# A change to a kernel

A Trainium2 kernel in raw Bass. Each change is traced through the code before it is run; then its result is given, and at the end why.

## The inputs

From the reference program:

~~~python
D_MODEL = 1024
BATCH = 1
SEQ = 512
DEPTH = 2
DEC_BATCH = 8
DEC_SEQ = 16
PAST_LEN = 256
CHUNK = 64
D_PLE = 256
D_FF = 2816
N_EVEN = (DEPTH + 1) // 2
N_ODD = DEPTH // 2
H_A = 4
DK_A = 128
DV_A = 128
CONV_A = 4
QKV_A = H_A * (2 * DK_A + DV_A)
H_B = 4
DK_B = 128
DV_B = 128
CONV_C = 3
MIX_EVEN = H_A * DV_A + H_B * DV_B
EPS = 1e-6
kernel_name = "hybrid_gdn_mlstm_shortconv_stream_step"
_drawn_inputs = setup_inputs
def setup_inputs(seed: int = 0) -> dict:
    key = jax.random.key(seed)
    ks = jax.random.split(key, 32)
    nrm = lambda k, s, sc: jax.random.normal(k, s, jnp.float32) * sc
    dt = jnp.exp(jax.random.uniform(ks[20], (N_EVEN, H_A), jnp.float32, np.log(1e-3), np.log(1e-1)))
    return {
        "x_prompt": nrm(ks[0], (BATCH, SEQ, D_MODEL), 1.0),
        "x_sample": nrm(ks[1], (DEC_BATCH, DEC_SEQ, D_MODEL), 1.0),
        "state_gdn_conv": nrm(ks[2], (N_EVEN, DEC_BATCH, CONV_A - 1, QKV_A), 1.0),
        "state_gdn_S": nrm(ks[3], (N_EVEN, DEC_BATCH, H_A, DK_A, DV_A), 0.1),
        "state_mlstm_C": nrm(ks[4], (N_EVEN, DEC_BATCH, H_B, DK_B, DV_B), 0.1),
        "state_mlstm_n": nrm(ks[5], (N_EVEN, DEC_BATCH, H_B, DK_B), 0.1),
        "state_mlstm_m": nrm(ks[6], (N_EVEN, DEC_BATCH, H_B), 1.0),
        "state_conv": nrm(ks[7], (N_ODD, DEC_BATCH, CONV_C - 1, D_MODEL), 1.0),
        "p_prompt": nrm(ks[8], (DEPTH, BATCH, SEQ, D_PLE), 1.0),
        "p_sample": nrm(ks[9], (DEPTH, DEC_BATCH, DEC_SEQ, D_PLE), 1.0),
        "norm_g": 1.0 + nrm(ks[10], (DEPTH, 4, D_MODEL), 0.02),
        "final_norm": 1.0 + nrm(ks[11], (D_MODEL,), 0.02),
        "ffn_w_gu": nrm(ks[12], (DEPTH, 2, D_MODEL, 2 * D_FF), D_MODEL ** -0.5),
        "ffn_w_d": nrm(ks[13], (DEPTH, 2, D_FF, D_MODEL), D_FF ** -0.5),
        "w_ple": nrm(ks[14], (DEPTH, D_PLE, D_MODEL), D_PLE ** -0.5),
        "w_ple_gate": nrm(ks[15], (DEPTH, D_MODEL, D_MODEL), D_MODEL ** -0.5),
        "w_in_even": nrm(ks[16], (N_EVEN, D_MODEL, sum(_even_split_sizes())), D_MODEL ** -0.5),
        "gdn_conv_w": nrm(ks[17], (N_EVEN, CONV_A, QKV_A), CONV_A ** -0.5),
        "gdn_a_log": jnp.log(jax.random.uniform(ks[18], (N_EVEN, H_A), jnp.float32, 1.0, 16.0)),
        "gdn_dt_bias": dt + jnp.log(-jnp.expm1(-dt)),
        "gdn_norm_w": 1.0 + nrm(ks[19], (N_EVEN, DV_A), 0.02),
        "mlstm_b_i": nrm(ks[21], (N_EVEN, H_B), 0.1),
        "mlstm_b_f": jnp.linspace(3.0, 6.0, H_B, dtype=jnp.float32)[None, :] + nrm(ks[22], (N_EVEN, H_B), 0.1),
        "mlstm_norm_w": 1.0 + nrm(ks[23], (N_EVEN, H_B * DV_B), 0.02),
        "w_out_even": nrm(ks[24], (N_EVEN, MIX_EVEN, D_MODEL), MIX_EVEN ** -0.5),
        "w_in_odd": nrm(ks[25], (N_ODD, D_MODEL, 3 * D_MODEL), D_MODEL ** -0.5),
        "conv_c_w": nrm(ks[26], (N_ODD, CONV_C, D_MODEL), CONV_C ** -0.5),
        "w_out_odd": nrm(ks[27], (N_ODD, D_MODEL, D_MODEL), D_MODEL ** -0.5),
    }
def setup_inputs(seed=0):
    import zlib
    import numpy as np
    out = dict(_drawn_inputs(seed))
    spreads = {}
    factors = {'final_norm': 2.824, 'gdn_norm_w': 6.08, 'mlstm_b_i': 4.322, 'mlstm_norm_w': 6.622}
    for name, (base, spread) in spreads.items():
        noise = np.random.default_rng([zlib.crc32(name.encode()), seed]).standard_normal(out[name].shape)
        drawn = base * np.exp(spread * noise) if base else spread * noise
        out[name] = __import__('jax').numpy.asarray(drawn.astype(out[name].dtype))
    for name, factor in factors.items():
        out[name] = (out[name] * factor).astype(out[name].dtype)
    return out
~~~

## The kernel

This version passes the check below. Parts that the changes do not touch are left out, as marked.

~~~python
import concourse.bass as bass
from concourse import mybir
from contextlib import ExitStack
def stream_step(nc, ins, outs):
    fp32 = mybir.dt.float32
    fp32r = mybir.dt.float32r
    ALU = mybir.AluOpType
    ACT = mybir.ActivationFunctionType
    P = 128
    BATCH, SEQ, D = ins["x_prompt"].shape
    DECB, DECT, _ = ins["x_sample"].shape
    DEPTH = ins["norm_g"].shape[0]
    DFF = ins["ffn_w_d"].shape[2]
    DPLE = ins["w_ple"].shape[1]
    HA, DK = ins["state_gdn_S"].shape[2:4]
    HB = ins["state_mlstm_C"].shape[2]
    assert BATCH == 1 and DECB * DECT == P and SEQ % P == 0 and HA == HB == 4 and DK == P
    T = SEQ + P
    HT = T // 2
    NTILE = T // P
# ... lines 21 to 28 left out
    LVL = 7
    LVLS = 4
    MW = P + 1
    ctx = ExitStack()
    with ctx:
# ... lines 34 to 66 left out
        xstage = at("xstage", [P, NTILE, D], B0)
# ... lines 68 to 70 left out
        ystage = at("ystage", [P, NTILE, D], XH0)
# ... lines 72 to 75 left out
        pstage = at("pstage", [P, NTILE, DPLE], B0 + 22 * PIECE)
# ... lines 77 to 130 left out
        level = sb("level", [P, LVL, P])
        C0 = place[0] - 4 * LVL * P
# ... lines 133 to 165 left out
        def heads(i):
            return bank(i).rearrange("p (h t) -> p h t", h=HA)
# ... lines 168 to 194 left out
        def W(i):
            return W9[:, i, 0:HA * P].rearrange("p (h t) -> p h t", h=HA)
        def state_products(h):
            return bank(2 + h // 2).rearrange("p (h w t) -> p h w t", h=2, w=2)[:, h % 2]
        def flat(i):
# ... lines 200 to 206 stand in the diff
        hi_ready = sem("hi_ready")
        lo_ready = sem("lo_ready")
        job_done = sem("job_done")
        slot_free = [sem(f"slot_free{i}") for i in range(4)]
        xg_hi = sem("xg_hi")
# ... lines 212 to 299 left out
        TAIL = [(0, 3), (3, NTILE)]
        ident_ready = sem("ident_ready")
        vec_loaded = sem("vec_loaded")
        core = {k: sem("core_" + k) for k in (
            "bcast",
            "prod", "expin", "c0", "x0", "xt0",
            "gam", "eg",
            "kk", "np", "tr", "ktr",
            "kend", "ctl", "x6", "xr",
            "m1", "d2", "d", "ks",
            "m1c", "rtok", "utok",
# ... lines 311 to 372 left out
        def hidden_taus(s, i, c0, c1):
            p, first = s["prod"], [e for e, _ in s["rounds"]]
# ... lines 375 to 390 left out
        def even_tile(s, q):
            return q in [e for e, _ in s["rounds"]]
        def round_of(s, q):
            return [q in r for r in s["rounds"]].index(True)
        def load_stage():
            nonlocal prod
            s = dict(kind="load", x=[], pads=[], prod=0, tau=0)
            for o in range(KD):
                s["x"].append(job("xT"))
                if o % 2:
                    if o == 1:
                        s["vec"] = job("vec")
                    s["pads"] += [job("pad") for _ in range(1 if o == 1 else 2)]
# ... lines 404 to 408 left out
        def ffn_stage(i, f, first_pair):
# ... lines 410 to 412 left out
            for part, cnt in enumerate(PARTS):
# ... lines 414 to 442 left out
                for o in range(KD):
                    blk((dn, o * P, j0 * P), cnt, "down")
                    if last and f == 1 and o == 1:
                        s["pT"] = [job("pT") for _ in range(KP)]
# ... lines 447 to 463 left out
        s = dict(kind="even_in", n0=len(blocks), prod=prod - 1, pos=[], l2=[], side=side(prod - 1))
# ... lines 465 to 472 left out
        for q in range(3):
            for h in range(HB):
                blk((w_in, bcol[q] + h * P), KD, "plain")
                s["pos"].append([8, 12, 20][q] + h)
                if q * HB + h >= HN_LAG:
                    s["l2"].append(job("hn"))
# ... lines 479 to 483 left out
        stages[-1]["pads"] = [job("pad") for _ in range((3 - len(jobs)) % 4)]
# ... lines 485 to 557 left out
        for kind, _ in jobs:
# ... lines 559 to 587 left out
        for kind, n in units:
# ... lines 589 to 602 left out
            for g, group in enumerate(slots):
                uses = [last_use[c] for c in group if last_use[c] is not None]
                hi_user[kind, n, g] = [(k, max(v for k_, v in uses if k_ == k)) for k in sorted({k for k, _ in uses})]
# ... lines 606 to 639 left out
        def next_unit(n, by):
            at_ = units.index(("block", n)) + by
# ... lines 642 to 653 left out
            if s["kind"] == "gu":
                act0 += s["count"]
            elif s["kind"] == "ple":
                act0 += KD
        class Tally:
            def __init__(self, engine):
                self.engine, self.counts = engine, {}
            def __call__(self, _, s):
                self.counts[s.name] = self.counts.get(s.name, 0) + 1
                self.engine.wait_ge(s, self.counts[s.name])
        block = ctx.enter_context(nc.Block())
        @block.sync
        def _(sp):
            def free_spot(kind, n):
                for k, m in raw_user[kind, n]:
                    if k == "block":
                        sp.wait_ge(lo_ready, m + 1)
# ... lines 671 to 676 left out
            def load_pair(p):
# ... lines 678 to 689 left out
                rows = w.rearrange("(k two p) c -> two p k c", two=2, p=P)
# ... lines 691 to 700 left out
            def load_x(half):
                z = slice(half * D // 2, (half + 1) * D // 2)
                sp.dma_start(xstage[:, 0:NTILE - 1, z], xp[:, :, z]).then_inc(in_loaded[5 * half], 16)
                sp.dma_start(xstage[:, NTILE - 1, z], xd[:, z]).then_inc(in_loaded[5 * half], 16)
# ... lines 705 to 718 left out
            for s in stages:
# ... lines 720 to 725 left out
                elif s["kind"] in ("down", "ple", "odd_in", "even_in"):
                    count = {"down": KD, "ple": 2 * KD, "odd_in": 3 * KD, "even_in": 2 * NA + 1}[s["kind"]]
                    for n in range(max(ahead, s["n0"]), s["n0"] + count):
# ... lines 729 to 733 left out
                        if "p_layer" in s and n == s["n0"] + 3:
                            sp.wait_ge(prod_done, 7 * len([p for p in units[:units.index(("block", n))] if p[0] == "pair"]))
                            i = s["p_layer"]
                            sp.dma_start(pstage[:, 0:NTILE - 1, :], ins["p_prompt"][i, 0].rearrange("(t p) d -> p t d", p=P)).then_inc(p_loaded, 16)
                            sp.dma_start(pstage[:, NTILE - 1, :], ins["p_sample"][i].rearrange("b t d -> (b t) d")).then_inc(p_loaded, 16)
# ... lines 739 to 746 left out
                elif s["kind"] == "core":
# ... lines 748 to 761 left out
                    sp.wait_ge(ml_dve, len(ML_DVE) * (NTILE - 1))
# ... lines 763 to 767 left out
                    sp.wait_ge(core["up"], NTILE - 1)
# ... lines 769 to 778 left out
            for t in range(NTILE):
                if t < NTILE - 1:
# ... lines 781 to 783 left out
                dst = outs["y_p"][0][t * P:(t + 1) * P, :] if t < NTILE - 1 else outs["y_s"].rearrange("b t d -> (b t) d")
                sp.dma_start(dst, ystage[:, t, :]).then_inc(out_stored, 16)
            sp.wait_ge(out_stored, (2 + 2 + 2 + HA + HB + 2 + 2 + NTILE) * 16)
        @block.gpsimd
        def _(pool):
# ... lines 789 to 808 left out
            def levels():
                step(pool.memset(level[:], 1.0))
                for l in range(LVL):
# ... lines 812 to 818 left out
            def low(n, kt):
                slot = raw_pos["block", n]
                pool.wait_ge(hi_ready, n + 1)
                pool.tensor_tensor(ring(wlo, n), raw[:, slot, 0:kt, :], ring(whi, n).bitcast(fp32),
                                   ALU.subtract).then_inc(lo_ready, 1)
            n = 2
            pool.wait_ge(lo_ready, 2)
            while n < NB:
# ... lines 827 to 829 left out
                if blocks[n][0][0] is None:
# ... lines 831 to 833 left out
                    pool.tensor_tensor(quad, wg[:].rearrange("p k (q c) -> p k q c", q=4), quadh,
                                       ALU.subtract).then_inc(lo_ready, 1)
# ... lines 836 to 840 left out
        def _(pe):
# ... lines 842 to 902 left out
            def mm_down(p, s, first):
# ... lines 904 to 910 left out
                def ts(which, c):
                    return lambda i: hidden_taus(s, i, c, c + 1)[which][:, 0]
# ... lines 913 to 976 left out
            def y_job(s, q):
                pe.wait_ge(y_in, q + 1)
                tposes(s["y"][q], [(t // 4, t % 4 * P, yg[:, q, t * P:(t + 1) * P]) for t in range(NTILE)])
            def unused_products(out, count):
                for _ in range(count):
# ... lines 982 to 1028 left out
                y_part(7, 1)
                sums_part(1)
            def spread(b, rows, first_row, t):
                for h in range(HA):
                    c = first_row + h
# ... lines 1034 to 1041 stand in the diff
                spread(0, R1, 0, t)
                spread(1, R1, 32, t)
                pe.transpose(bank(4)[:, 0:P], R1[:, tile(t)], ident[:]).then_inc(core["bcast"], 1)
            def z_fill(s, filled, count):
                xh_, xl_ = s["side"]
# ... lines 1047 to 1062 left out
            def delta_tile(s, filled, t):
                L = LVL
                q, k = qkv[:, 0:HA, tile(t)], qkv[:, HA:2 * HA, tile(t)]
                li, l2 = (LVL - 1) * t, (LVL - 2) * t
# ... lines 1067 to 1070 left out
                per_head(4, lambda h: k[:, h], lambda h: W(0)[:, h]).then_inc(core["kk"], 1)
                if t:
                    pe.wait_ge(core["up"], t)
                per_head(3, lambda h: k[:, h], lambda h: q[:, h]).then_inc(core["np"], 1)
                mlstm_part(t, "gates")
                z_fill(s, filled, 6)
# ... lines 1077 to 1087 stand in the diff
                        for h in range(HA):
                            last = pe.transpose(bank(3)[:, h * P:(h + 1) * P], k[:, h], ident[:])
                        last.then_inc(core["ktr"], 1)
                        z_fill(s, filled, 6)
# ... lines 1092 to 1107 stand in the diff
                pe.wait_ge(z_out, 4 * t + 3)
                for h in range(HA):
                    last = pe.transpose(bank(4)[:, h * P:(h + 1) * P], W(6)[:, h], ident[:])
                last.then_inc(core["rt"], 1)
                z_fill(s, filled, 6)
                pe.wait_ge(core["rtok"], t + 1)
                per_head(3, lambda h: W(7)[:, h], lambda h: W(8)[:, h]).then_inc(core["u"], 1)
# ... lines 1115 to 1119 left out
                per_head(3, lambda h: W(3)[:, h], lambda h: W(1)[:, h]).then_inc(core["o"], 1)
# ... lines 1121 to 1144 left out
            def sample_tile():
                t, w = NTILE - 1, DECT
                L = LVLS
                q, k = qkv[:, 0:HA, tile(t)], qkv[:, HA:2 * HA, tile(t)]
                li, l2 = (LVL - 1) * t, (LVL - 2) * t
                pe.wait_ge(core["prod"], t + 1)
                per_head(4, lambda h: k[:, h], lambda h: W(0)[:, h]).then_inc(core["kk"], 1)
                pe.wait_ge(z_out, 4 * t)
                per_head(5, lambda h: k[:, h], lambda h: q[:, h]).then_inc(core["np"], 1)
# ... lines 1154 to 1162 left out
                    last = pe.transpose(bank(4)[:, h * P:(h + 1) * P], W(7)[:, h], ident[:])
                last.then_inc(core["tr"], 1)
                unused_products(bank(6)[:, 0:P], 5)
                for l in range(1, L):
                    pe.wait_ge(core["ctl"], li + l)
# ... lines 1168 to 1188 stand in the diff
                        both = qkv[:, h:h + HA + 1:HA, SEQ + b * w:SEQ + (b + 1) * w]
                        if b % 2 == 0:
                            unused_products(bank(0)[:, 0:P], 1)
                        last = pe.matmul(state_products(h)[:, :, b * w:(b + 1) * w], sg[:, h, b, :], both, start=True, stop=True)
                last.then_inc(core["ks"], 1)
# ... lines 1194 to 1203 left out
                per_head(4, lambda h: W(7)[:, h], lambda h: W(8)[:, h]).then_inc(core["u"], 1)
# ... lines 1205 to 1207 left out
                per_head(0, lambda h: W(1)[:, h], lambda h: W(5)[:, h]).then_inc(core["o"], 1)
# ... lines 1209 to 1265 left out
            def sample_num(h):
                w = DECT
                q = qkv[:, 8:8 + HB, tile(NTILE - 1)]
# ... lines 1269 to 1279 left out
            def sample_part(part):
                t = NTILE - 1
# ... lines 1282 to 1292 left out
                elif part == "qk":
                    pe.wait_ge(ms_dve, MS_DVE.index("gates") + 1)
                    last = per_head(6, lambda h: k[:, h], lambda h: q[:, h])
# ... lines 1296 to 1310 left out
                else:
                    pe.wait_ge(z_out, 4 * (NTILE - 1))
# ... lines 1313 to 1315 left out
            def mlstm_part(t, part):
# ... lines 1317 to 1336 left out
                elif part == "qk":
                    last = per_head(6, lambda h: k[:, h], lambda h: q[:, h])
# ... lines 1339 to 1366 left out
            for s in stages:
                kind = s["kind"]
                if kind == "load":
                    def x_job(q):
                        if q % (KD // 2) == 0:
                            pe.wait_ge(in_loaded[5 * (q // (KD // 2))], 2 * 16)
                        tposes(s["x"][q], [(t // 4, t % 4 * P, xstage[:, t, q * P:(q + 1) * P]) for t in range(NTILE)])
# ... lines 1374 to 1412 left out
                elif kind == "down":
                    if s.get("split"):
# ... lines 1415 to 1417 left out
                    for o in range(2 if s.get("split") else 0, KD):
# ... lines 1419 to 1426 left out
                        if o == 1 and "pT" in s:
                            pe.wait_ge(p_loaded, 32 * (s["layer"] + 1))
                            for q, j in enumerate(s["pT"]):
                                tposes(j, [(t // 4, t % 4 * P, pstage[:, t, q * P:(q + 1) * P]) for t in range(NTILE)])
                elif kind == "even_in":
# ... lines 1432 to 1440 left out
                    for b in range(NA):
                        mm(n + NA + 1 + b, *s["side"])
                        if b >= HN_LAG:
                            q = b - HN_LAG
                            pe.wait_ge(hn_sq, s["hn0"] + q + 1)
                            sum_job(s["l2"][q], [sq, ut][q % 2])
                elif kind == "core":
# ... lines 1448 to 1450 left out
                    for t in range(NTILE - 1):
# ... lines 1452 to 1481 left out
        def _(act):
# ... lines 1483 to 1489 left out
            def prep(n):
# ... lines 1491 to 1493 left out
                if blocks[n][0][0] is None:
                    act.wait_ge(in_loaded[4], 2 * 16)
                    act.copy(ring(whi, n).rearrange("p k (q c) -> p k q c", q=4)[:, :, :, 0:4],
                             wg[:].rearrange("p k (q c) -> p k q c", q=4)).then_inc(hi_ready, 1)
                else:
                    act.copy(ring(whi, n), raw[:, raw_pos["block", n], 0:kt, :]).then_inc(hi_ready, 1)
            def prep_pair(p, g):
# ... lines 1501 to 1505 left out
                act.copy(group_ring(whi, p, g), group_raw(p, g)).then_inc(pair_hi, 1)
            def prep_next(n, by):
                unit = next_unit(n, by)
# ... lines 1509 to 1512 left out
                elif next_unit(n, by - 1)[0] == "block":
# ... lines 1514 to 1524 left out
            def tau_round(t, i):
                act.wait_ge(tau_ready, KH * t + i + 1)
                act.copy(tau_hi[:, i], tau_row[:, i]).then_inc(tau_high, 1)
# ... lines 1528 to 1540 left out
            def y_copy(s, q):
                j = s["y"][q]
                act.wait_ge(job_done, done_at(j))
                own(act.copy(ystage[:, 0:4, q * P:(q + 1) * P], ps[j % 4][:, 0, :].rearrange("p (t c) -> p t c", c=P)).then_inc(act_own, 1), act_own)
                own(act.copy(ystage[:, 4, q * P:(q + 1) * P], ps[j % 4][:, 1, 0:P]).then_inc(y_copied, 1), y_copied)
                act.sem_inc(slot_free[j % 4], 1)
            def tail(s):
# ... lines 1548 to 1558 left out
                def y_part(unit, q, part):
# ... lines 1560 to 1562 left out
                    own(act.copy(ystage[:, a:b, q * P:(q + 1) * P],
# ... lines 1564 to 1586 left out
                act.activation(ystage[:, NTILE - 1, :], ystage[:, NTILE - 1, :], ACT.Copy, scale=gcol[:, NTILE - 1:NTILE]).then_inc(y_act, 1)
# ... lines 1588 to 1602 left out
            def mlstm_part(t, part):
# ... lines 1604 to 1613 left out
                elif part == "vt":
                    last = act.copy(V8[:, 5, :].rearrange("p (h c) -> p h c", h=HB)[:, :, 0:P], heads(6))
# ... lines 1616 to 1622 left out
            for s in stages:
                kind = s["kind"]
                if kind == "load":
# ... lines 1626 to 1636 left out
                    for q, j in enumerate(s["x"]):
                        act.wait_ge(job_done, done_at(j))
                        own(act.copy(x[:, q, 0:SEQ], ps[j % 4][:, 0, :]).then_inc(act_own, 1), act_own)
# ... lines 1640 to 1653 left out
                    def first_out(n, out):
                        j = block_job[n]
                        act.wait_ge(job_done, done_at(j))
                        act.copy(halves(out[:]), ps[j % 4][:, :, 0:HT]).then_inc(slot_free[j % 4], 1)
# ... lines 1658 to 1662 left out
                elif kind == "gu":
                    p0, count, n0 = s["p0"], s["count"], s["n0"]
                    def copy_part(p, at_, out, src):
                        act.wait_ge(prod_done, 7 * p + at_)
                        act.copy(out, src).then_inc(pair_copied, 1)
# ... lines 1668 to 1670 left out
                    def high(q):
                        act.wait_ge(hid_ready, s["act_h"] + q + 1)
                        if even_tile(s, q):
                            act.copy(hidden_taus(s, round_of(s, q), 2, 3)[2][:, 0], hf[:, HT:T]).then_inc(h_kept, 1)
                            act.copy(other(s["prod"])[0][:, q, 0:HT], hf[:, 0:HT]).then_inc(hid_high, 1)
                        else:
                            act.copy(other(s["prod"])[0][:, q, :], hf[:]).then_inc(hid_high, 1)
                    def taus_high(i):
                        act.wait_ge(h_tau_rows, s["tau0"] + i + 1)
                        for c0, c1 in tau_pieces(s, i):
                            high_, _, row = hidden_taus(s, i, c0, c1)
                            last = act.copy(high_, row)
# ... lines 1683 to 1739 left out
                    for q in range(s["plain"], count):
# ... lines 1741 to 1763 left out
                        if q - 2 in [e for e, _ in s["rounds"]]:
# ... lines 1765 to 1803 left out
                elif kind == "even_in":
# ... lines 1805 to 1834 left out
                    for b in range(NA):
                        q = b - HN_LAG
                        if q >= 0:
                            if q == 0:
                                act.wait_ge(conv_out, NA)
                            head_squares(s, q, s["l2"], qkv[:, q, :])
                        if b >= 2:
                            prep_next(n + NA + 1 + b, 2)
                        if q >= 0:
                            head_root(s, q, s["l2"][q], 1.0)
                elif kind == "core":
                    z0 = s["z0"]
                    def z_copy(half):
# ... lines 1848 to 1853 left out
                        act.copy(z_at(Z_ORDER[i], c), bank([5, 5, 4, 5][half % 4])[:, 0:HT].rearrange("p (i j) -> p i j", i=4)).then_inc(z_out, 1)
                        if c:
                            act.sem_inc(slot_free[j % 4], 1)
                    for t in range(NTILE - 1):
                        L = LVL
                        li, l2 = (LVL - 1) * t, (LVL - 2) * t
                        prep(z0 + [2, 3, 5, 7][t])
                        act.wait_ge(core["expin"], t + 1)
                        act.activation(W(1), W(1), ACT.Exp).then_inc(core["gam"], 1)
                        act.activation(W(2), heads(1), ACT.Exp)
# ... lines 1864 to 1871 stand in the diff
                                z_copy(4 * t + 1)
                            if l == 4 and t:
                                prep(z0 + [4, 6, 8][t - 1])
                        z_copy(4 * t + 2)
                        act.wait_ge(core["rt"], t + 1)
                        act.copy(W(8), heads(4)).then_inc(core["rtok"], 1)
                        act.wait_ge(core["u"], t + 1)
                        act.copy(W(1), heads(3)).then_inc(core["utok"], 1)
                        z_copy(4 * t + 3)
                    t = NTILE - 1
                    li = (LVL - 1) * t
# ... lines 1883 to 1905 left out
                    for h in range(HA):
                        own(act.activation(W(1)[:, h], heads(1)[:, h], ACT.Relu, scale=-1.0, bias=gcols[:, h:h + 1]).then_inc(act_own, 1), act_own)
                    act.activation(W(1), W(1), ACT.Exp, scale=-1.0).then_inc(core["gam"], 1)
                    act.activation(W(2), heads(1), ACT.Exp)
# ... lines 1910 to 1916 stand in the diff
                    act.wait_ge(ms_pe, MS_PE.index("qin") + 1)
                    act.activation(VS(1), heads(7), ACT.Exp).then_inc(ms_act, 1)
                    for q in range(2 * HA):
                        if q % HA == 0:
                            act.wait_ge(z_scaled, 4 * (NTILE - 1) if q else 10)
# ... lines 1922 to 1925 left out
                    act.copy(W(8), heads(4)).then_inc(core["rtok"], 1)
# ... lines 1927 to 1929 left out
                    act.copy(VS(5), heads(6)).then_inc(ms_act, 1)
# ... lines 1931 to 1933 left out
                    act.copy(W(1), heads(4)).then_inc(core["utok"], 1)
                    act.wait_ge(ms_pe, MS_PE.index("kt") + 1)
                    act.copy(VS(6), heads(6)).then_inc(ms_act, 1)
# ... lines 1937 to 1949 left out
                    def o_cast(q):
                        if q % HA == 0:
                            act.wait_ge(o_gated, q + HA)
                        act.copy(hh[:, q, :], qkv[:, 16 + q, :]).then_inc(o_high, 1)
# ... lines 1954 to 1957 left out
                    act.copy(nout[0:HB, 0:P], bank(0)[0:HB, P:2 * P]).then_inc(states_done, 1)
                    act.copy(nout[0:DECB, P:], bank(1)[0:DECB, :]).then_inc(states_done, 1)
                    for q in range(HA, 2 * HA):
                        o_cast(q)
                elif kind == "ple":
# ... lines 1963 to 1978 left out
                    for at_, (what, o) in enumerate(s["order"]):
# ... lines 1980 to 1982 left out
                        if what == "emb":
                            j = block_job[n]
                            act.wait_ge(job_done, done_at(j))
                            own(act.copy(halves(sig[:, o, :]), ps[j % 4][:, :, 0:HT]).then_inc(emb_copied, 1), emb_copied)
# ... lines 1987 to 2012 left out
        def _(dve):
# ... lines 2014 to 2024 left out
            def pair_low(p, g):
                dve.wait_ge(pair_hi, group_at(p, g))
                dve.tensor_tensor(group_ring(wlo, p, g), group_raw(p, g), group_ring(whi, p, g).bitcast(fp32),
                                  ALU.subtract).then_inc(pair_lo, 1)
            def sums_13(p):
# ... lines 2030 to 2034 left out
                dve.tensor_tensor(wsum[:, 1:3, 0:kt], up[:, :, 0, 0:kt], up[:, 0, 1, 0:kt].unsqueeze(1).to_broadcast([P, 2, kt, P]),
                                  ALU.subtract if is_down(p) else ALU.add).then_inc(dve_own, 1)
                own.counts[dve_own.name] = own.counts.get(dve_own.name, 0) + 1
                return own.counts[dve_own.name]
# ... lines 2039 to 2042 left out
            def sums_4(p):
                dve.wait_ge(sums_ready, 2 * p + 1)
                if is_down(p):
                    m = strassen_tiles(p)
                    dve.tensor_tensor(quarter(p, 1)[:, 0:m], quarter(p, 3)[:, 0:m], wsum[:, 0, 0:m], ALU.subtract).then_inc(sums_ready, 1)
                else:
                    dve.tensor_tensor(quarter(p, 1), wsum[:, 0], quarter(p, 3), ALU.add).then_inc(sums_ready, 1)
            def tau_sums(t, i, g):
# ... lines 2051 to 2054 left out
                o1(dve.scalar_tensor_tensor(out[:, 2], x[:, 2 * i + 1, HT:T], vec1[:, go:go + 1], back, ALU.mult, ALU.subtract))
                o1(dve.scalar_tensor_tensor(out[:, 1], even, vec1[:, ge:ge + 1], back, ALU.mult, ALU.subtract))
                o1(dve.scalar_tensor_tensor(out[:, 0], even, vneg[:, ge:ge + 1], out[:, 2], ALU.mult, ALU.subtract))
                own(dve.scalar_tensor_tensor(out[:, 3], odd, vneg[:, go:go + 1], out[:, 0], ALU.mult, ALU.subtract).then_inc(tau_ready, 1), tau_ready)
# ... lines 2059 to 2063 left out
            def tau_rest(t, i):
                dve.wait_ge(tau_high, KH * t + i + 1)
                own(dve.tensor_tensor(tau_lo[:, i], tau_row[:, i], tau_hi[:, i].bitcast(fp32), ALU.subtract).then_inc(tau_low, 1), tau_low)
            def next_pair(n, by):
                unit = next_unit(n, by)
                return unit[1] if unit is not None and unit[0] == "pair" and next_unit(n, by - 1)[0] == "block" else None
            def pair_ahead(n):
                for by, step in ((2, 0), (1, 1)):
                    p = next_pair(n, by)
# ... lines 2073 to 2081 left out
            def x_low(p, j, g):
                dve.wait_ge(xg_hi, 8 * p + j + 1)
                high, low = side(p)
                own(dve.scalar_tensor_tensor(low[:, j, :], x[:, j, :], vec1[:, g + j:g + j + 1], high[:, j, :].bitcast(fp32),
                                             ALU.mult, ALU.subtract).then_inc(xg_ready, 1), xg_ready)
# ... lines 2087 to 2171 left out
            def masked(l, li):
                own(dve.tensor_tensor(W(1), W(4), over_heads(level[:, l, :]), ALU.mult).then_inc(core["ctl"], 1), core["ctl"])
            def delta_head(t):
# ... lines 2175 to 2178 left out
                for h in range(HA):
                    sm = core["expin"] if h == HA - 1 else dve_own
                    own(dve.tensor_scalar(W(1)[:, h], heads(1)[:, h], gcols[:, h:h + 1], 0.0, ALU.subtract, ALU.min).then_inc(sm, 1), sm)
# ... lines 2182 to 2191 left out
                own(dve.tensor_tensor(W(7), over_heads(ident[:]), W(7), ALU.subtract).then_inc(core["xt0"], 1), core["xt0"])
                own(dve.transpose(flat(6), flat(7)).then_inc(core["x0"], 1), core["x0"])
                dve.wait_ge(core["np"], t + 1)
                mul(W(5), heads(3), W(1))
                masked(1, 0)
                dve.wait_ge(core["eg"], t + 1)
# ... lines 2198 to 2212 stand in the diff
            def delta_tile(t):
                z = slice(t * P, (t + 1) * P)
                q, v = qkv[:, 0:HA, z], qkv[:, 16:16 + HA, z]
                delta_head(t)
                mul(W(0), W(0), W(2))
                mlstm_part(t, "gates")
                for l in range(1, LVL):
                    delta_level(t, l, LVL)
                    if l == 2:
                        mul(q, q, W(2))
                    for part in {1: ["qk"], 2: ["q"]}.get(l, []):
# ... lines 2224 to 2230 left out
                own(dve.tensor_tensor(W(6), v, heads(3), ALU.subtract).then_inc(core["rT"], 1), core["rT"])
                mlstm_part(t, "out")
                mlstm_part(t, "up0")
                if t < NTILE - 2:
# ... lines 2235 to 2240 left out
            def sample_tile():
                t = NTILE - 1
# ... lines 2243 to 2246 left out
                L = LVLS
                li, l2 = (LVL - 1) * t, (LVL - 2) * t
# ... lines 2249 to 2260 left out
                own(dve.tensor_tensor(W(7), W(4), over_heads(level[:, 0, :]), ALU.mult).then_inc(core["c0"], 1), core["c0"])
                masked(1, li)
                dve.wait_ge(core["tr"], 1)
                own(dve.tensor_tensor(W(6), over_heads(ident[:]), heads(4), ALU.subtract).then_inc(core["x0"], 1), core["x0"])
                dve.wait_ge(core["eg"], t + 1)
# ... lines 2266 to 2286 stand in the diff
                mul(k, W(0), W(2))
# ... lines 2288 to 2294 stand in the diff
                mul(VS(0), VS(0), incl[:, 1, :].unsqueeze(1).to_broadcast([P, HB, P]))
                dve.wait_ge(ms_pe, MS_PE.index("qk") + 1)
                ms(dve.scalar_tensor_tensor(VS(3), heads(6), scale, VS(0), ALU.mult, ALU.mult))
                dve.wait_ge(ms_act, MS_ACT.index("qin") + 1)
# ... lines 2299 to 2309 left out
                for h in range(HA):
                    sm = core["rT"] if h == HA - 1 else dve_own
                    own(dve.tensor_tensor(W(6)[:, h], v[:, h], state_products(h)[:, 1], ALU.subtract).then_inc(sm, 1), sm)
# ... lines 2313 to 2349 left out
                def low(q_):
                    dve.wait_ge(o_high, q_ + 1)
                    own(dve.tensor_tensor(hl[:, q_, :], qkv[:, 16 + q_, :], hh[:, q_, :].bitcast(fp32), ALU.subtract).then_inc(h_ready, 1), h_ready)
# ... lines 2353 to 2373 left out
                own.counts[ms_dve.name] += 1
# ... lines 2375 to 2427 left out
            for s in stages:
                kind = s["kind"]
                if kind == "load":
# ... lines 2431 to 2436 left out
                    def low(n):
                        slot = raw_pos["block", n]
                        dve.wait_ge(hi_ready, n + 1)
                        dve.tensor_tensor(ring(wlo, n), raw[:, slot, 0:KD, :], ring(whi, n).bitcast(fp32),
                                          ALU.subtract).then_inc(lo_ready, 1)
# ... lines 2442 to 2471 left out
                elif kind == "gu":
# ... lines 2473 to 2491 left out
                    def hidden_low(q):
# ... lines 2493 to 2497 left out
                        own(dve.tensor_tensor(low[:, q, w], hf[:, w], high[:, q, w].bitcast(fp32), ALU.subtract).then_inc(h_ready, 1), h_ready)
                    def tau_rows(q):
# ... lines 2500 to 2503 left out
                        if even_tile(s, q):
                            o1(dve.tensor_tensor(row[1], hf[:, 0:HT], hf[:, HT:T], ALU.subtract))
                            return
                        o1(dve.tensor_tensor(row[0], hf[:, HT:T], row[1], ALU.subtract))
                        dve.wait_ge(h_kept, s["tau0"] + i + 1)
                        o1(dve.scalar_tensor_tensor(row[2], hf[:, HT:T], -1.0, row[2], ALU.mult, ALU.subtract))
                        own(dve.tensor_tensor(row[3], hf[:, 0:HT], row[0], ALU.subtract).then_inc(h_tau_rows, 1), h_tau_rows)
                    def taus_low(i):
                        dve.wait_ge(h_tau_high, s["tau0"] + i + 1)
                        for c0, c1 in tau_pieces(s, i):
                            high_, low_, row = hidden_taus(s, i, c0, c1)
                            last = dve.tensor_tensor(low_, row, high_.bitcast(fp32), ALU.subtract)
# ... lines 2516 to 2523 left out
                    def down_x(p, o, which):
                        j, out = pair_job[p][1 - which], [gt, ut][which]
# ... lines 2526 to 2604 left out
                    for q in range(s["plain"], count):
# ... lines 2606 to 2638 left out
                        if q - 3 in [e for e, _ in s["rounds"]]:
# ... lines 2640 to 2677 left out
                elif kind == "down":
                    for o in range(KD):
# ... lines 2680 to 2700 left out
                        if "pT" in s and 0 < o <= KP:
                            for q, j in [(o - 1, s["pT"][o - 1])]:
                                done(j)
                                for c, z in ((0, slice(0, SEQ)), (1, slice(SEQ, T))):
# ... lines 2705 to 2708 left out
                                    own(dve.tensor_tensor(low[:, PH + q, z], ps[j % 4][:, c, 0:w], high[:, PH + q, z].bitcast(fp32),
                                                          ALU.subtract).then_inc(sm, 1), sm)
                                free(j)
                elif kind == "even_in":
# ... lines 2713 to 2771 left out
                    def decay_rows():
# ... lines 2773 to 2778 left out
                        for dst, row, end in zip(seg(R1[64:68, :]), seg(R(hf_)), seg(R(hf_), True)):
                            o1(dve.tensor_tensor(dst, end.to_broadcast(row.shape), row, ALU.subtract))
                    def forget_rows():
                        dve.wait_ge(row_act, 2)
                        o1(dve.scalar_tensor_tensor(R(fg_), R(hi_), -1.0, R(ct_), ALU.mult, ALU.subtract))
# ... lines 2784 to 2789 left out
                    def maximum_rows():
# ... lines 2791 to 2795 left out
                        o1(dve.tensor_tensor(R2[0:4, :], R(sq_), R(ct_), ALU.subtract))
                        for dst, row, m_ in zip(seg(R2[32:36, :]), seg(R2[0:4, :]), (minr[:, 0:NP], minr[:, NP:NSEG])):
                            o1(dve.tensor_tensor(dst, row, m_.unsqueeze(2).to_broadcast(row.shape), ALU.add))
                    def key_rows():
                        o1(dve.tensor_scalar(R2[64:68, :], R(ct_), -1.0, None, ALU.mult))
                        o1(dve.tensor_tensor(R(hf_), R(ig_), R(sq_), ALU.subtract))
# ... lines 2802 to 2817 left out
                elif kind == "core":
                    dve.wait_ge(out_stored, 4 * 16)
                    for t in range(NTILE - 1):
# ... lines 2821 to 2861 left out
                elif kind == "odd_in":
# ... lines 2863 to 2890 left out
                    for b in range(KD):
# ... lines 2892 to 2906 left out
                        own(dve.tensor_tensor(low[:, b, :], hf[:], high[:, b, :].bitcast(fp32), ALU.subtract).then_inc(h_ready, 1), h_ready)
def kernel(**inputs):
# ... lines 2909 to 2913 left out
    for name, value in inputs.items():
        a = np.ascontiguousarray(value)
        arrays["in_" + name] = a
        ins[name] = nc.dram_tensor("in_" + name, a.shape, mybir.dt.from_np(a.dtype), kind="ExternalInput").ap()
    xp, xs = arrays["in_x_prompt"].shape, arrays["in_x_sample"].shape
    conv, S, C = (arrays["in_state_" + k].shape for k in ("gdn_conv", "gdn_S", "mlstm_C"))
# ... lines 2920 to 2928 left out
~~~

## The check

Each version is built for the chip and then run in the instruction-level simulator with its race detector on. The run must end, and the outputs must be finite and agree with the reference within bounds. A version can fail by a data race, a semaphore race, a deadlock, NaN or inf, wrong values, a read of memory that it has not written, or a refusal by the build. The simulator fills memory that was never written with NaN and refuses most reads of bytes that still belong to an earlier tile.

## Change 1, to the kernel above

~~~diff
--- before.py
+++ after.py
@@ -200,7 +200,17 @@
             return W9[:, i, 0:HA * P]
         def quad_level(l):
             return 2 << l <= 32
-        D2_PROMPT = (NTILE - 1) * sum(not quad_level(l) for l in range(1, LVL - 1))
+        TWO = [range(0, HA // 2), range(HA // 2, HA)]
+        D2_PROMPT = 2 * (NTILE - 1) * sum(not quad_level(l) for l in range(1, LVL - 1))
+        def half_at(t, l, g):
+            return 2 * ((LVL - 1) * t + l - 1) + g + 1
+        def x6_at(t, l, g):
+            return 2 * ((LVL - 2) * t + l - 1) + g + 1
+        def sample_at(l):
+            return 2 * (LVL - 1) * (NTILE - 1) + l
+        X6_PROMPT = 2 * (LVL - 2) * (NTILE - 1)
+        def two(v, g):
+            return v[:, TWO[g].start:TWO[g].stop]
         def V(i):
             return V8[:, i, 0:HA * P].rearrange("p (h t) -> p h t", h=HA)
         raw_loaded = [sem(f"raw_loaded{i}") for i in range(4)]
@@ -1034,8 +1044,8 @@
                     last = pe.matmul(bank(b)[:, h * P:(h + 1) * P], ident[:, c:c + 1].to_broadcast([P, P]), rows[:, tile(t)],
                                      start=True, stop=True)
                 return last
-            def per_head(b, lhsT, rhs, N=P):
-                for h in range(HA):
+            def per_head(b, lhsT, rhs, N=P, which=range(HA)):
+                for h in which:
                     last = pe.matmul(bank(b)[:, h * P:(h + 1) * P], lhsT(h), rhs(h), start=True, stop=True)
                 return last
             def token_rows(t):
@@ -1077,11 +1087,12 @@
                 for l in range(1, L):
                     z_fill(s, filled, Z_M1[l])
                     pe.wait_ge(core["ctl"], li + l)
-                    if l == 1:
-                        pe.wait_ge(core["x0"], t + 1)
-                    else:
-                        pe.wait_ge(core["x6"], l2 + l - 1)
-                    per_head(0, lambda h: W(1)[:, h], lambda h: W(6)[:, h]).then_inc(core["m1"], 1)
+                    for g in range(2):
+                        if l == 1:
+                            pe.wait_ge(core["x0"], t + 1)
+                        else:
+                            pe.wait_ge(core["x6"], x6_at(t, l - 1, g))
+                        per_head(0, lambda h: W(1)[:, h], lambda h: W(6)[:, h], which=TWO[g]).then_inc(core["m1"], 1)
                     if l == 1:
                         pe.wait_ge(core["xt0"], t + 1)
                         pe.wait_ge(core["eg"], t + 1)
@@ -1092,16 +1103,17 @@
                     for part in {1: ["qin"], 2: ["floor"], 3: ["kin"], 4: ["kt"], 5: ["den"], 6: ["up0"]}[l]:
                         mlstm_part(t, part)
                     z_fill(s, filled, Z_D[l])
-                    pe.wait_ge(core["m1c"], li + l)
-                    if l > 1:
-                        pe.wait_ge(core["xr"], li + l - 1)
-                    if l < L - 1 and not quad_level(l):
-                        per_head(2, lambda h: W(7)[:, h], lambda h: W(8)[:, h]).then_inc(core["d2"], 1)
-                    per_head(1, lambda h: W(8)[:, h], lambda h: W(7)[:, h]).then_inc(core["d"], 1)
+                    for g in range(2):
+                        pe.wait_ge(core["m1c"], half_at(t, l, g))
+                        if l > 1:
+                            pe.wait_ge(core["xr"], half_at(t, l - 1, g))
+                        if l < L - 1 and not quad_level(l):
+                            per_head(2, lambda h: W(7)[:, h], lambda h: W(8)[:, h], which=TWO[g]).then_inc(core["d2"], 1)
+                        per_head(1, lambda h: W(8)[:, h], lambda h: W(7)[:, h], which=TWO[g]).then_inc(core["d"], 1)
                     for part in {1: ["qk"], 2: ["vt"], 4: ["num"]}.get(l, []):
                         mlstm_part(t, part)
                 z_fill(s, filled, 7)
-                pe.wait_ge(core["xr"], li + L - 1)
+                pe.wait_ge(core["xr"], half_at(t, L - 1, 1))
                 per_head(3, lambda h: pS[:, h], lambda h: W(0)[:, h]).then_inc(core["ks"], 1)
                 z_fill(s, filled, 7)
                 pe.wait_ge(core["rT"], t + 1)
@@ -1168,21 +1180,21 @@
                     if l == 1:
                         pe.wait_ge(core["x0"], t + 1)
                     else:
-                        pe.wait_ge(core["x6"], l2 + l - 1)
+                        pe.wait_ge(core["x6"], X6_PROMPT + l - 1)
                     per_head(0, lambda h: W(1)[:, h], lambda h: W(6)[:, h]).then_inc(core["m1"], 1)
                     if l == 1:
                         pe.wait_ge(core["xt0"], t + 1)
                         unused_products(bank(6)[:, 0:P], 5)
                     else:
                         sample_part({2: "gates", 3: "qin"}[l])
-                    pe.wait_ge(core["m1c"], li + l)
+                    pe.wait_ge(core["m1c"], sample_at(l))
                     if l > 1:
-                        pe.wait_ge(core["xr"], li + l - 1)
+                        pe.wait_ge(core["xr"], sample_at(l - 1))
                     if l < L - 1:
                         per_head(2, lambda h: W(7)[:, h], lambda h: W(8)[:, h]).then_inc(core["d2"], 1)
                     per_head(1, lambda h: W(8)[:, h], lambda h: W(7)[:, h]).then_inc(core["d"], 1)
                 sample_part("qk")
-                pe.wait_ge(core["xr"], li + L - 1)
+                pe.wait_ge(core["xr"], sample_at(L - 1))
                 pe.wait_ge(states_loaded, 16 * HA)
                 for h in range(HA):
                     for b in range(DECB):
@@ -1864,8 +1876,9 @@
                         act.activation(kcol[:, 4:8], gcols[:, GC - HA:GC], ACT.Exp).then_inc(core["eg"], 1)
                         z_copy(4 * t)
                         for l in range(1, L):
-                            act.wait_ge(core["m1"], li + l)
-                            act.copy(W(8), heads(0)).then_inc(core["m1c"], 1)
+                            for g in range(2):
+                                act.wait_ge(core["m1"], half_at(t, l, g))
+                                act.copy(two(W(8), g), two(heads(0), g)).then_inc(core["m1c"], 1)
                             for part in {1: ["gates", "qin"], 2: ["floor"], 3: ["vt", "kin"], 4: ["kt"], 5: ["den"]}.get(l, []):
                                 mlstm_part(t, part)
                             if l == 2:
@@ -1910,7 +1923,7 @@
                     act.activation(kcol[:, 4:8], gcols[:, GC - HA:GC], ACT.Exp).then_inc(core["eg"], 1)
                     act.copy(qkv[:, 16:16 + HA, (t - 1) * P:t * P], heads(2)).then_inc(o_kept, 1)
                     for l in range(1, LVLS):
-                        act.wait_ge(core["m1"], li + l)
+                        act.wait_ge(core["m1"], sample_at(l))
                         act.copy(W(8), heads(0)).then_inc(core["m1c"], 1)
                     act.wait_ge(ms_dve, MS_DVE.index("gates") + 1)
                     act.activation(VS(0), VS(0), ACT.Exp).then_inc(ms_act, 1)
@@ -2198,15 +2211,16 @@
             def delta_level(t, l, L):
                 li, l2 = (LVL - 1) * t, (LVL - 2) * t
                 if l < L - 1:
-                    dve.wait_ge(core["m1c"], li + l)
+                    dve.wait_ge(core["m1c"], half_at(t, l, 1))
                     masked(l + 1, li)
-                    if not quad_level(l):
-                        dve.wait_ge(core["d2"], t + 1)
-                        own(dve.tensor_tensor(W(6), W(6), heads(2), ALU.subtract).then_inc(core["x6"], 1), core["x6"])
-                dve.wait_ge(core["d"], li + l)
-                own(dve.tensor_tensor(W(7), W(7), heads(1), ALU.subtract).then_inc(core["xr"], 1), core["xr"])
-                if quad_level(l):
-                    own(dve.transpose(flat(6), flat(7)).then_inc(core["x6"], 1), core["x6"])
+                for g in range(2):
+                    if l < L - 1 and not quad_level(l):
+                        dve.wait_ge(core["d2"], 2 * t + g + 1)
+                        own(dve.tensor_tensor(two(W(6), g), two(W(6), g), two(heads(2), g), ALU.subtract).then_inc(core["x6"], 1), core["x6"])
+                    dve.wait_ge(core["d"], half_at(t, l, g))
+                    own(dve.tensor_tensor(two(W(7), g), two(W(7), g), two(heads(1), g), ALU.subtract).then_inc(core["xr"], 1), core["xr"])
+                    if quad_level(l):
+                        own(dve.transpose(two(W(6), g), two(W(7), g)).then_inc(core["x6"], 1), core["x6"])
                 if l == 1:
                     dve.wait_ge(core["ktr"], t + 1)
                     o1(dve.tensor_tensor(W(3), heads(3), kcol[:, 4:8].unsqueeze(2).to_broadcast([P, HA, P]), ALU.mult))
@@ -2266,21 +2280,21 @@
                 dve.wait_ge(core["ktr"], t + 1)
                 o1(dve.tensor_tensor(W(3), heads(2), kcol[:, 4:8].unsqueeze(2).to_broadcast([P, HA, P]), ALU.mult))
                 own(dve.tensor_tensor(W(7), over_heads(ident[:]), W(7), ALU.subtract).then_inc(core["xt0"], 1), core["xt0"])
-                dve.wait_ge(core["m1c"], li + 1)
+                dve.wait_ge(core["m1c"], sample_at(1))
                 masked(2, li)
                 dve.wait_ge(core["d2"], D2_PROMPT + 1)
                 own(dve.tensor_tensor(W(6), W(6), heads(2), ALU.subtract).then_inc(core["x6"], 1), core["x6"])
-                dve.wait_ge(core["d"], li + 1)
+                dve.wait_ge(core["d"], sample_at(1))
                 own(dve.tensor_tensor(W(7), W(7), heads(1), ALU.subtract).then_inc(core["xr"], 1), core["xr"])
                 keep_state(t - 1, gcol)
-                dve.wait_ge(core["m1c"], li + 2)
+                dve.wait_ge(core["m1c"], sample_at(2))
                 masked(3, li)
                 dve.wait_ge(core["d2"], D2_PROMPT + 2)
                 own(dve.tensor_tensor(W(6), W(6), heads(2), ALU.subtract).then_inc(core["x6"], 1), core["x6"])
                 dve.wait_ge(ms_pe, MS_PE.index("gates") + 1)
                 dve.wait_ge(job_done, done_at(block_job[core_stage["z0"] + 7]))
                 own(dve.tensor_copy(gcol[:, 4:8], bank(7)[:, 96:100]).then_inc(gcol_kept, 1), gcol_kept)
-                dve.wait_ge(core["d"], li + 2)
+                dve.wait_ge(core["d"], sample_at(2))
                 own(dve.tensor_tensor(W(7), W(7), heads(1), ALU.subtract).then_inc(core["xr"], 1), core["xr"])
                 dve.wait_ge(core["np"], t + 1)
                 mul(q, q, W(2))
@@ -2288,7 +2302,7 @@
                 for h in range(HB):
                     ins_ = dve.tensor_scalar(VS(0)[:, h], heads(6)[:, h], gcol[:, 4 + h:5 + h], 0.0, ALU.add, ALU.min)
                     (ms if h == HB - 1 else o1)(ins_)
-                dve.wait_ge(core["d"], li + 3)
+                dve.wait_ge(core["d"], sample_at(3))
                 own(dve.tensor_tensor(W(7), W(7), heads(1), ALU.subtract).then_inc(core["xr"], 1), core["xr"])
                 mul(W(5), heads(5), W(5))
                 dve.wait_ge(ms_act, MS_ACT.index("gates") + 1)
~~~

### Trace

1. Hunks in order.
   - Helpers: `TWO`, `half_at`, `x6_at`, `sample_at`, `X6_PROMPT` and `two` are added, and `D2_PROMPT` doubles.
   - `per_head` gains `which`, defaulting to all heads.
   - PE `delta_tile`: m1 (bank 0), d2 (bank 2) and d (bank 1) are issued per pair of heads, with waits on x6, m1c and xr per half.
   - PE `sample_tile`: thresholds only, on x6, m1c and xr.
   - ACT prompt: the copy of bank 0 into W(8) is made per half.
   - ACT sample: one m1 threshold.
   - DVE `delta_level`: the W(6) and W(7) updates are per half, and the transpose takes `two(...)` in place of `flat(...)`.
   - DVE sample: m1c and d thresholds.

2. Do the counts agree? LVL = 7 and NTILE = 5, so there are four prompt tiles of six levels.
   - m1, m1c, d and xr each rise by 12 per tile. `half_at(0,1,0)` = 1, `half_at(1,3,0)` = 2*(6+2)+1 = 17, `half_at(3,6,1)` = 2*23+2 = 48.
   - The sample tile starts at `sample_at(1)` = 2*6*4+1 = 49, and `sample_at(3)` = 51.
   - These agree with one increment per half, followed by one per sample level.

3. The x6 and d2 counts. `quad_level(l)` is `2 << l <= 32`, true for l = 1 to 4.
   - x6 is incremented twice at each of levels 1 to 4 by the transpose and twice at level 5 by the subtract, so ten per tile. Level 6 does neither.
   - `x6_at(0,1,0)` = 1, `x6_at(3,5,1)` = 2*(15+4)+2 = 40, and `X6_PROMPT` = 2*5*4 = 40.
   - d2 is incremented only at level 5, two per tile; the waits `2 * t + g + 1` run 1 to 8, and `D2_PROMPT` = 2*4*1 = 8.
   - No threshold is off by one.

4. Can the halves deadlock? At l = 1 PE issues m1 for g = 0 and g = 1 after x0 and ctl, ACT copies each, and PE issues d for g = 0 after m1c.
   - DVE waits `half_at(t, l, 1)` of m1c, which needs only m1 of g = 1, already issued by PE before d.
   - At l = 2, m1 of g = 0 needs x6 of (1,0), produced by DVE after d of (1,0). PE has issued d of both halves by then.
   - At l = 5 PE issues d2 and d of g = 0; DVE waits d2, then d, in the same order.
   - `ctl` for level l+1 comes from `masked`, before the halves. No cycle appears in the printed waits.

5. SBUF hazards. W(1) is rewritten by `masked(l + 1, li)` only after m1c of g = 1, so both m1 halves have finished reading it.
   - W(8) half 0 at level l+1 is written after m1(l+1,0), which waited for x6(l,0).
   - At a quad level that x6 follows d(l,0), the last reader of this half.
   - At level 5 x6(5,0) follows only d2(5,0), while d(5,0) also reads W(8) half 0. PE issues d(5,0) before m1(6,0), and the TensorE page states that matmuls complete in program order, so m1's increment covers it.
   - W(7) half 0 is overwritten after d(l,0), while PE may read half 1; those bytes are disjoint.

6. The transpose operand. `two(W(6), g)` is [P, 2, 128] with heads adjacent, where `flat(6)` was [P, 512].
   - Its 256 contiguous elements hold whole 32-column blocks, so a blockwise transpose gives the same half. Engine and memory are unchanged.
   - Whether the builder accepts three dimensions there is not shown.

7. PSUM bank 0, the producer and reader of m1. PE runs

   `per_head(0, lambda h: W(1)[:, h], lambda h: W(6)[:, h], which=TWO[g]).then_inc(core["m1"], 1)`

   for g = 0, then g = 1. `bank(0)[:, h * P:(h + 1) * P]` gives columns 0 to 255 for g = 0 and 256 to 511 for g = 1. That is 512 fp32 = 2 KiB, one single bank, on all 128 partitions.
   - ACT runs `act.wait_ge(core["m1"], half_at(t, l, g))` and then `act.copy(two(W(8), g), two(heads(0), g))`.
   - At t = 0, l = 1: m1 reaches 1 after heads 0 and 1, and ACT may start reading bank 0. PE's next wait, `pe.wait_ge(core["x0"], t + 1)`, is already satisfied from g = 0, so PE goes on at once to write heads 2 and 3 into bank 0.
   - Is there any wait on m1c between the two? The first, `half_at(t, l, g)`, stands after the whole m1 loop, in the d loop. Nothing orders ACT's read of half 0 against PE's write of half 1.

8. Do disjoint columns excuse that? The Trainium skill's PSUM page says that TensorE writing while ScalarE or VectorE accesses the same bank and 32-partition quadrant raises `PSUM_COLLISION` even for disjoint columns. The hardware does not stall, and readers mostly get wrong data. All four quadrants are shared here.
   - Before the change one increment followed all four heads, and the next m1 came only after the copy, so the bank was never shared.

9. Later trips and the other banks.
   - At l = 2 to 5 m1 of g = 1 waits `x6_at(t, l - 1, 1)`, which DVE produces without regard to ACT's copy. That may spread the two in time but orders nothing.
   - Bank 1: DVE reads `two(heads(1), 0)` after d of g = 0, while PE writes g = 1 after only m1c of g = 1. This is the same pattern against VectorE.
   - Bank 2 at level 5: DVE reads half 0 after d2 of g = 0, while PE writes half 1 unordered with that read.
   - At l = 6 d of g = 0 waits xr of (5,0), and DVE may still be reading half 1 of bank 1 for xr of (5,1).

10. Remaining hunks. The sample changes only move thresholds, already checked. The `xr` wait before `ks` is `half_at(t, L - 1, 1)`, the last half, so W(7) is complete. Left-out lines could hold other waits on these semaphores, and nothing is assumed about them.

11. Weighing. Counts, SBUF ordering and progress close. The fault met first is at tile 0, level 1: PE writes columns 256 to 511 of bank 0 while ACT may read columns 0 to 255, with no wait between them. It then recurs in banks 1 and 2 against DVE. A three-dimensional transpose refused by the build is a smaller possibility. If the checker compared only bytes, the version would likely pass. The forecast is a PSUM bank conflict between two engines, reported as a race.

Verdict before the run: it fails with a data race (chance of passing: 30 in 100).

### Result

The version failed with a data race.

~~~text
PsumBankConflict: PSUM bank conflict (core 0): Activation READ(ps0) and the earlier PE WRITE(ps0) both use PSUM bank 0, partitions 0-31, and nothing orders them: the earlier instruction is PE instruction #4312 and engine Activation is only synchronized with PE instructions through #4310.
Prior Instruction I-6419 :  PE Matmult out=[dt.float32@ps0_set+384:[[1024, 128], [1, 128]]] in=[dt.float32@W9_90_set+3480:[[4644, 128], [1, 128]], dt.float32@W9_90_set+900:[[4644, 128], [1, 128]]] start_tensor_calc=True stop_tensor_calc=True tile_size=(128, 128) tile_position=(0, 0)  update:S[core_m1]++1
Current Instruction I-21767 : ACT TensorCopy wait:S[core_m1]>=1 out=[dt.float32@W9_90_set+4128:[[4644, 128], [1, 256]]] in=[dt.float32@ps0_set:[[1024, 128], [1, 256]]]  update:S[core_m1c]++1
~~~

## Trying a fix

Step 7 found it. Prior PE write: `ps0_set+384`, head 3 of `g = 1`; current ACT read: columns 0–255 after `core_m1>=1`. ACT knows PE through #4310, not #4312. Ordering waits keep halves; step 9's banks 1 and 2 need them too.

~~~diff
--- before.py
+++ after.py
@@ -1088,5 +1088,5 @@
                     z_fill(s, filled, Z_M1[l])
                     pe.wait_ge(core["ctl"], li + l)
-                    for g in range(2):
+                    def half_m1(g):
                         if l == 1:
                             pe.wait_ge(core["x0"], t + 1)
@@ -1094,4 +1094,5 @@
                             pe.wait_ge(core["x6"], x6_at(t, l - 1, g))
                         per_head(0, lambda h: W(1)[:, h], lambda h: W(6)[:, h], which=TWO[g]).then_inc(core["m1"], 1)
+                    half_m1(0)
                     if l == 1:
                         pe.wait_ge(core["xt0"], t + 1)
@@ -1106,6 +1107,8 @@
                     for g in range(2):
                         pe.wait_ge(core["m1c"], half_at(t, l, g))
-                        if l > 1:
-                            pe.wait_ge(core["xr"], half_at(t, l - 1, g))
+                        if g == 0:
+                            half_m1(1)
+                        if l > 1 or g:
+                            pe.wait_ge(core["xr"], half_at(t, l, g) - 1)
                         if l < L - 1 and not quad_level(l):
                             per_head(2, lambda h: W(7)[:, h], lambda h: W(8)[:, h], which=TWO[g]).then_inc(core["d2"], 1)
~~~

The second m1 half now follows ACT's first copy. Each d half waits for every earlier `xr`, so DVE has left bank 1, and at level 5 also bank 2, whose subtract precedes that `xr`. Increment counts stay unchanged. Moving the second m1 behind the mLSTM parts could deadlock if a left-out PE part waits for later ACT work. The three-dimensional transpose's values are also untested. Neither seems likely, so passing is favoured. Chance of passing: 77 in 100.

The patched version passed the check.

The pass confirms that ordered halves clear the conflict, and that the three-dimensional transpose builds and keeps the values within bounds. The patched version was not run on a chip. The patch cures the fault and keeps both halves. It gives up the overlap of the second half's writes with the first half's read in banks 0, 1 and 2. The waits for banks 1 and 2 were not run alone. The deadlock risk, a guess at left-out lines, did not occur.

## Why change 1 failed

The rule is the one on the PSUM page of the Trainium skill: a TensorE write and a ScalarE or VectorE access must not meet in one bank and quadrant, even at disjoint columns. Before the change one increment followed all four heads, and the next write of the bank came only after its reader had finished. A chip would be harmed if the accesses overlap: error 1004 and mostly wrong data in the reader. That is not run.

The trace in hindsight. The forecast was right. Steps 7 and 8 decided it: one bank, no m1c wait between the halves, and disjoint columns no excuse. The fault showed at the tile and level given in step 11.

Step 9 is false in "after only m1c of g = 1": for l > 1 PE also waits `core["xr"]` at `half_at(t, l - 1, g)`. That wait concerns the previous level, so the bank 1 conflict with DVE stands. The conflicts in banks 1 and 2 follow from the printed waits, but no run reported them; the patched version orders both.

Step 6's doubt is settled: the build accepted the transpose, and the patched version keeps it. Step 11's "would likely pass" is a guess. The recounted semaphore values of steps 2 and 3 hold.

To carry over. When a PSUM result is split so that a reader starts after the first part, check that the later parts go to another bank or to other quadrants, or wait for that reader; disjoint columns of one bank and quadrant can still collide.
